# A change to a kernel

A Trainium2 kernel in raw Bass. Each change is traced through the code before it is run; then its result is given, and at the end why.

## The inputs

From the reference program:

~~~python
D_MODEL = 1024
BATCH = 1
SEQ = 512
DEPTH = 1
HEAD_DIM = 64
HEADS_PER_GROUP = 4
DILATED_GROUPS = ((128, 1), (512, 4), (2048, 16))
N_GROUPS = len(DILATED_GROUPS)
N_ATTN_HEADS = N_GROUPS * HEADS_PER_GROUP
ATTN_WIDTH = N_ATTN_HEADS * HEAD_DIM
ATTN_OUT_WIDTH = HEADS_PER_GROUP * HEAD_DIM
ROT_DIM = HEAD_DIM // 4
ROPE_THETA = 500000.0
BLOCK = 128
POOL_WINDOWS = (2, 4, 8, 16)
POOL_GROUP_WIDTH = 128
POOL_WIDTH = len(POOL_WINDOWS) * POOL_GROUP_WIDTH
N_BRANCHES = 2
IN_WIDTH = 3 * ATTN_WIDTH + POOL_WIDTH + N_BRANCHES * D_MODEL
D_FF = 2816
RMS_EPS = 1e-6
DEPTH_2 = 2
CHUNK = 64
N_MIXERS = 2
N_HEADS = 16
HEAD_DIM_2 = D_MODEL // N_HEADS
IDX_HEADS = 8
IDX_DIM = 64
TOPK_MAX = 256
Q_BLOCK = 128
ROPE_THETA_2 = 10000.0
SSM_GROUP = 16
N_GROUPS_2 = D_MODEL // SSM_GROUP
SSM_STATE = 64
CONV_W = 3
EPS = 1e-6
NEG = -1e30
N_ATTN = (DEPTH_2 + 1) // 2
N_SSM = DEPTH_2 // 2
IN_COLS = 3 * D_MODEL + IDX_HEADS * IDX_DIM + IDX_DIM + IDX_HEADS
def setup_inputs(seed=0):
    out = dict(first_inputs(seed))
    for name, value in second_inputs(seed + 1).items():
        if name != "x":
            out[name + "_2"] = value
    return out
def setup_inputs(seed=0):
    import zlib
    import numpy as np
    out = dict(_drawn_inputs(seed))
    spreads = {}
    factors = {'ffn1_norm': 5.332,
     'mix_norm': 5.013,
     'pool_scale': 5.573,
     'ffn2_norm': 6.749,
     'norm_mix_2': 8.0,
     'norm_ffn_2': 6.393,
     'attn_q_gain_2': 8.0,
     'attn_k_gain_2': 8.0,
     'ssm_a_re_2': 64.0,
     'ssm_a_im_2': 35.64,
     'ssm_log_dt_2': 43.32,
     'ssm_b_re_2': 46.888,
     'ssm_b_im_2': 48.896,
     'ssm_c_re_2': 46.64,
     'ssm_c_im_2': 51.92,
     'ffn_conv_b_2': 6.872}
    for name, (base, spread) in spreads.items():
        noise = np.random.default_rng([zlib.crc32(name.encode()), seed]).standard_normal(out[name].shape)
        drawn = base * np.exp(spread * noise) if base else spread * noise
        out[name] = __import__('jax').numpy.asarray(drawn.astype(out[name].dtype))
    for name, factor in factors.items():
        out[name] = (out[name] * factor).astype(out[name].dtype)
    return out
~~~

## The kernel

This version passes the check below. Parts that the changes do not touch are left out, as marked.

~~~python
from contextlib import ExitStack
import numpy as np
import concourse.bass as bass
from concourse import mybir
F32 = mybir.dt.float32
I32 = mybir.dt.int32
ALU = mybir.AluOpType
ACT = mybir.ActivationFunctionType
AX = mybir.AxisListType
P = 128
T = 512
D = 1024
KC = D // P
F = 2816
FC = F // P
NB = T // P
EPS = 1e-6
RING = 4
# ... lines 19 to 23 left out
HALF = T // 2
# ... lines 25 to 33 left out
TOPK = min(256, T // 4)
ROUNDS = TOPK // 8
# ... lines 36 to 41 left out
CONST = {}
def shape_constants():
# ... lines 44 to 61 left out
    cos, sin = np.ones((P, T)), np.zeros((P, T))
# ... lines 63 to 71 left out
    first = band & (kj >= P)
# ... lines 73 to 101 left out
VROWS = {}
VTILES = 6
def vector_rows():
    at = 0
# ... lines 106 to 116 left out
def vector_columns(inputs):
    rows = np.zeros((VTILES * P, P), np.float32)
    def put(at, x):
        x = np.asarray(x).reshape(-1, P)
        rows[at:at + x.shape[0]] = x
# ... lines 122 to 127 left out
    for name in ("attn_q_gain_2", "attn_k_gain_2"):
        gain = np.asarray(inputs[name]).reshape(2, HD // 2)
        put(VROWS[name], np.tile(gain, (2, 1)))
        put(VROWS[name + " swapped"], np.tile(gain[::-1], (2, 1)))
# ... lines 132 to 152 left out
def ffn_events(k):
# ... lines 154 to 156 left out
    for q in range(KC // 2):
        events += [("down", q, name) for name in ("P1", "P6", "P7", "P5", "slot0", "slot1", "P2", "P4", "P3")]
# ... lines 159 to 168 left out
COPIES0 = running([FC + (KC // 2 if k in STRASSEN_DOWN else 0) for k in range(4)])
IN_COPIES0 = running([len(x) * (NP - 1) for x in INNER])
QUADS0 = running([Q_UP[k] + (KC // 2 * Q_DOWN if k in STRASSEN_DOWN else 0) for k in range(4)])
# ... lines 172 to 178 stand in the diff
          ("ffn3", FFN_SLOTS[3], FFN_TILES[3])]
SLOT0, TILE0 = {}, {}
_n = _e = 0
# ... lines 182 to 188 left out
def slot_frees():
    frees = {}
    def put(n, e):
        frees[n] = e
# ... lines 193 to 210 left out
    for s in range(6 + 8):
        put(n + s, e + 7 * s + 7)
    n, e = n + 14, e + 7 * 14
    for s in range(2):
        put(n + s, e + 2 * s + 2)
    n, e = n + 2, e + 4
    for s in range(3):
        put(n + s, e + 16)
    n, e = n + 3, e + 16
    for s in range(4):
        put(n + s, e + 7 * s + 7)
    n, e = SLOT0["mix2"], TILE0["mix2"]
    put(n, e + 2)
    put(n + 1, e + 4)
    put(n + 2, e + 5)
    n, e = n + 3, e + 6
# ... lines 227 to 235 stand in the diff
        put(n + s, e + 7 * s + 7)
    n, e = SLOT0["ssm"], TILE0["ssm"]
    for w in range(2):
        put(n + w, e + GLU["plain", 1, w])
    for b in range(1, 4):
        for w in range(2):
            put(n + 2 * b + w, e + GLU[b, w, "P3"])
# ... lines 243 to 253 left out
def build(nc, a, out, stop=None):
    ctx = ExitStack()
    with ctx:
        def sb(name, shape, dt=F32):
            return ctx.enter_context(nc.sbuf_tensor(name, shape, dt))
        def sem(name):
            return ctx.enter_context(nc.semaphore(name))
        xT = sb("xT", [P, KC, T])
        hT = sb("hT", [P, KC, T])
# ... lines 263 to 269 left out
        sq = sb("sq", [P, 2, T])
# ... lines 271 to 273 left out
        act_t = sb("act_t", [P, 4, T])
        phase = sb("phase", [P, 24576])
        extra = sb("extra", [P, 3 * P])
        ps = ctx.enter_context(nc.psum_tensor("ps", [P, 8, T], F32))
        def C(name, rows=P):
            lo, hi = CONST[name]
            return const[0:rows, lo:hi]
# ... lines 281 to 299 left out
        u2 = sb("u2", [P, 2, HALF])
# ... lines 301 to 361 left out
        w_loaded = [sem(f"w_loaded{i}") for i in range(RING)]
        tile_done = sem("tile_done")
# ... lines 364 to 380 left out
        cond_done = sem("cond_done")
        ada_step = sem("ada_step")
        mod_done = sem("mod_done")
# ... lines 384 to 395 stand in the diff
        o_copied = sem("first_output_products_copied")
        o_quad = sem("output_quadrant_steps")
        s_scores = sem("scores1")
        s_soft = sem("soft1")
        s_sum = sem("sum1")
# ... lines 401 to 430 left out
        def slot_wait(pe, n):
            pe.wait_ge(w_loaded[n % RING], 16 * (n // RING + 1))
        def load_slot(sp, n, src, dst_cols=None):
            if n >= RING:
                sp.wait_ge(tile_done, FREES[n - RING])
            _, c, w = src.shape
            dst = ring[:, n % RING, 0:c * w].rearrange("p (c w) -> p c w", c=c)
            sp.dma_start(dst, src).then_inc(w_loaded[n % RING], 16)
# ... lines 439 to 461 left out
        def wtile(n, c, chunks, lo, hi):
            width = {KC: WCOL, FC // 2: WCOL}[chunks]
            return ring[:, n % RING, c * width + lo:c * width + hi]
        def h_before(norm):
            return KC * (norm - (norm > 3))
        def down_pe(pe, k, after_half=None):
# ... lines 468 to 470 left out
            for q in range(4):
                for s in range(2):
                    slot_wait(pe, nd + 2 * q + s)
# ... lines 474 to 490 left out
        def up_blocks(n):
            x = ring[:, n % RING, 0:SLOT_W].rearrange("p (j c x) -> p j c x", j=2, c=KC // 2)
            return x[:, 0, :, 0:P], x[:, 1, :, 0:P], x[:, 0, :, P:], x[:, 1, :, P:]
# ... lines 494 to 496 left out
        def mixes(n, chunks):
            x = ring[:, n % RING, SLOT_W:].rearrange("p (s c x) -> p s c x", s=3, c=KC // 2)
            return x[:, 0, 0:chunks], x[:, 1, 0:chunks], x[:, 2, 0:chunks]
        def left_of(blocks, sums):
            a11, a12, a21, a22 = blocks
            s1, s2, s4 = sums
            return {"P1": a11, "P2": a12, "P3": s4, "P4": a22, "P5": s1, "P6": s2, "P7": a21}
        COMBINED_AT = {"P5": 1, "P6": 2, "P7": 3, "P3": 4}
        def combine(pool, i, blocks, sums):
            a11, a12, a21, a22 = blocks
            s1, s2, s4 = sums
            pool.tensor_tensor(s1, a21, a22, ALU.add).then_inc(combined, 1)
            pool.wait_ge(combined, i + 1)
            pool.tensor_tensor(s2, s1, a11, ALU.subtract).then_inc(combined, 1)
            pool.tensor_tensor(a21, a11, a21, ALU.subtract).then_inc(combined, 1)
            pool.wait_ge(combined, i + 2)
            pool.tensor_tensor(s4, a12, s2, ALU.subtract).then_inc(combined, 1)
# ... lines 514 to 519 left out
        def combine_pool(pool, k):
            n0, e0 = SLOT0[f"ffn{k}"], TILE0[f"ffn{k}"]
            for p in range(NP):
                for w in range(2):
                    n = n0 + 2 * p + w
                    pool.wait_ge(w_loaded[n % RING], 16 * (n // RING + 1))
# ... lines 526 to 540 left out
        T1_AT, T2_AT, T3_AT, T4_AT = 1, 2, 3, 4
        MIXED_OF = {"P5": T1_AT, "P6": T2_AT, "P7": T3_AT, "P4": T4_AT}
        def h_mix_dve(dve, k):
            i, h0 = 4 * k, h_before(NORM_OF_FFN[k])
            lo, hi = slice(0, KC // 2), slice(KC // 2, KC)
            b11, b12, b21, b22 = (hT[:, c, t * HALF:(t + 1) * HALF] for c in (lo, hi) for t in range(2))
            t1, t2, t4 = (hx[:, s] for s in range(3))
# ... lines 548 to 568 left out
        def h_inner_mix(dve, k, w, name):
            b11, b12, b21, b22 = inner_right(w)
            t1, t2, t4 = inner_sums(k, w)[0]
# ... lines 572 to 587 left out
        def h_inner_last_pool(pool, k):
            b11, b12, b21, b22 = inner_right(4)
            t1, t2, t4 = inner_sums(k, 4)[0]
# ... lines 591 to 598 left out
        def strassen_up_pe(pe, k):
            n0, e0 = SLOT0[f"ffn{k}"], TILE0[f"ffn{k}"]
            norm, h0 = NORM_OF_FFN[k], h_before(NORM_OF_FFN[k])
            right = {"P1": lambda c: hT[:, c, 0:HALF], "P2": lambda c: hT[:, KC // 2 + c, 0:HALF],
# ... lines 603 to 605 left out
            def inner(p, w, name):
                b11, b12, b21, b22 = inner_right(w)
                t1, t2, t4 = inner_sums(k, w)[0]
                tokens = {"P1": b11, "P2": b21, "P3": b22, "P4": t4, "P5": t1, "P6": t2, "P7": b12}[name]
                left = left_of(inner_left(k, p, w), inner_sums(k, w)[1])[name]
# ... lines 611 to 639 left out
            for p in range(NP):
                bank_of["P4"] = 0 if p else 2
                for w, name in pair_steps(k, p):
# ... lines 643 to 666 left out
                    left = left_of(up_blocks(n), mixes(n, KC // 2))[name]
# ... lines 668 to 674 left out
        def strassen_down_pe(pe, k, between=None):
            n0 = SLOT0[f"ffn{k}"] + FC
            x0 = KC * NORM_OF_FFN[k]
            def right(name, r):
                b11, b12, b21, b22 = (gT[:, (4 * r + j) * HALF:(4 * r + j + 1) * HALF] for j in range(4))
                return {"P1": b11, "P2": b21, "P3": b22, "P4": gx(r, 2), "P5": gx(r, 0), "P6": gx(r, 1), "P7": b12}[name]
            for q in range(KC // 2):
                bank_of = {name: 4 * (q % 2) + b for name, b in
                           (("P1", 0), ("P2", 0), ("P6", 1), ("P7", 2), ("P4", 2), ("P5", 3), ("P3", 3))}
                for half, names in enumerate((("P1", "P6", "P7", "P5"), ("P2", "P4", "P3"))):
                    for g, (lo, hi) in enumerate(GROUPS):
# ... lines 686 to 688 left out
                        for name in names:
# ... lines 690 to 715 left out
                            left = left_of(down_blocks(n, hi - lo), mixes(n, hi - lo))[name]
# ... lines 717 to 852 left out
        def strassen_silu_act(act, k, after=lambda p: None):
# ... lines 854 to 897 left out
        def strassen_silu_dve(dve, k, after=lambda p: None):
# ... lines 899 to 936 left out
        def strassen_down_act(act, k, after=lambda q: None):
# ... lines 938 to 946 left out
        def strassen_residual_dve(dve, k, factor, add=None):
# ... lines 948 to 1024 left out
        def residual_dve(dve, n, tile, bank_of, factor, after=None, squares=True):
# ... lines 1026 to 1040 left out
        def sum_columns(pe, src, at, first, last, step=1, moving=None):
# ... lines 1042 to 1166 left out
        def shift_act(act, n, first, shift, after=None):
# ... lines 1168 to 1209 left out
        def out_combine_pool(pool, at, n, q, steps=range(4)):
# ... lines 1211 to 1226 left out
        def out_mix_dve(dve, at, c, b11, b12, b21, b22, t1, t2, t4, steps=range(4)):
# ... lines 1228 to 1317 left out
        def swap_halves_act(act, dst, src, signal):
            for part in range(4):
                to, of = part * 32, (part ^ 1) * 32
                act.activation(dst[to:to + 32], src[of:of + 32], ACT.Copy).then_inc(signal, 1)
# ... lines 1322 to 1324 left out
        PRODUCTS = ("P1", "P6", "P7", "P5", "P2", "P4", "P3")
# ... lines 1326 to 1383 left out
            def gemm(out, n, t, src, chunks=KC, first=None):
                for c in range(chunks):
                    if first is not None:
                        first(c)
                    mm = pe.matmul(out, wtile(n, c, KC, t * P, (t + 1) * P), src(c),
                                   start=(c == 0), stop=(c == chunks - 1))
                mm.then_inc(tile_done, 1)
# ... lines 1391 to 1575 left out
        def mix1_act(act):
# ... lines 1577 to 1584 left out
            def first(s, bank):
# ... lines 1586 to 1648 left out
        def mix1_dve(dve):
            lo, hi = slice(0, KC // 2), slice(KC // 2, KC)
            b11, b12, b21, b22 = (hT[:, c, t * HALF:(t + 1) * HALF] for c in (lo, hi) for t in range(2))
            t1, t2, t3, t4 = (token_mix[:, n] for n in range(4))
# ... lines 1653 to 1659 left out
            def quad_step(s, step, banks, c12, c21, c22):
                u = u2[:, s % 2, :]
                dve.wait_ge(tile_done, e1 + E_SLOTS + 7 * s + (2, 3, 4, 6, 7)[step - 1])
                if step == 1:
                    dve.wait_ge(m_copied, s + 1)
                    ins = dve.tensor_tensor(u, u, ps[:, banks[1], 0:HALF], ALU.add)
                elif step == 2:
                    dve.wait_ge(m_quad, 5 * s + 1)
                    ins = dve.tensor_tensor(c22, u, ps[:, banks[2], 0:HALF], ALU.add)
                elif step == 3:
                    dve.wait_ge(m_quad, 5 * s + 2)
                    ins = dve.tensor_tensor(c22, c22, ps[:, banks[3], 0:HALF], ALU.add)
                elif step == 4:
                    ins = dve.tensor_tensor(c21, u, ps[:, banks[2], 0:HALF], ALU.add)
                else:
                    ins = dve.tensor_tensor(c12, u, ps[:, banks[3], 0:HALF], ALU.add)
# ... lines 1676 to 1683 left out
                dve.tensor_tensor(out, of(x), of(C("cos")), ALU.mult).then_inc(roped, 1)
                dve.wait_ge(swapped, 4 * (t + 1))
                dve.tensor_tensor(turned, turned, C("sin"), ALU.mult).then_inc(roped, 1)
                dve.wait_ge(roped, 3 * t + 2)
                dve.tensor_tensor(out, out, of(turned), ALU.add).then_inc(roped, 1)
            for s in range(6):
                base = 4 if s % 2 == 0 else 0
                banks = (base, base + 1, base + 2, base + 3)
                c12, c21, c22 = (projected[s % 2][:, j * HALF:(j + 1) * HALF] for j in (1, 2, 3))
# ... lines 1693 to 1788 left out
            for m in range(KC):
# ... lines 1790 to 1792 left out
                dve.tensor_tensor(act_t[:, m % 2, :], ps[:, m % 2, :], gates[KC + m], ALU.mult).then_inc(s_merge, 1)
# ... lines 1794 to 1810 left out
        def mix1_pool(pool):
            for s in range(6 + 8):
                n = n1 + 3 + s
                a11, a12, a21, a22 = up_blocks(n)
                s1w, s2w, s4w = mixes(n, KC // 2)
                pool.wait_ge(w_loaded[n % RING], 16 * (n // RING + 1))
                pool.tensor_tensor(s1w, a21, a22, ALU.add).then_inc(m_combined, 1)
                pool.wait_ge(m_combined, 4 * s + 1)
                pool.tensor_tensor(s2w, s1w, a11, ALU.subtract).then_inc(m_combined, 1)
                pool.tensor_tensor(a21, a11, a21, ALU.subtract).then_inc(m_combined, 1)
                pool.wait_ge(m_combined, 4 * s + 2)
                pool.tensor_tensor(s4w, a12, s2w, ALU.subtract).then_inc(m_combined, 1)
# ... lines 1823 to 1886 left out
        def tables_act(act):
            act.wait_ge(s_ang, 8)
            act.activation(C("sin"), C("cos"), ACT.Sin, scale=C("half_sign")).then_inc(s_sin, 1)
            act.activation(C("cos"), C("cos"), ACT.Abs).then_inc(s_sin, 1)
            act.wait_ge(s_sin, 2)
            act.activation(C("cos"), C("cos"), ACT.Sin, bias=C("half_pi"), scale=-1.0).then_inc(s_sin, 1)
        r2 = Region()
        qk2 = r2.take(16 * T).rearrange("p (j t) -> p j t", j=16)
        v2 = r2.take(NB * D).rearrange("p (i d) -> p i d", i=NB)
        r_index = r2.at
        index_qk = r2.take(5 * T)
        iqk = index_qk.rearrange("p (j t) -> p j t", j=5)
        score = r2.take(SALL)
        work = r2.take(SALL)
# ... lines 1901 to 1906 stand in the diff
        nm2 = r2.take(6)
        sum2 = r2.take(6)
        r_gained = r2.at
        gained = [r2.take(T) for _ in range(4)]
        out_mix2 = phase[:, r_gained:r_gained + 3 * (KC // 2) * HALF].rearrange("p (s c t) -> p s c t", s=3, c=KC // 2)
        assert r_gained + 3 * (KC // 2) * HALF <= 24576
        def heads_right(name, c):
            return {"P1": qk2[:, c, 0:HALF], "P2": qk2[:, KC // 2 + c, 0:HALF],
# ... lines 1915 to 1922 stand in the diff
        assert V_DONE[-1] == 12
        FILLERS = [*range(1, 9), *range(10, 18), *range(19, 27)]
        rbuf = (acc, rs)
        weight_rows = sq[0:IDX, 0, :]
        evac2 = sem("proj2_evacuated")
# ... lines 1928 to 1930 left out
        s_hlog = sem("head_logarithms")
        roped2 = sem("index_roped")
        s_logit = sem("index_logits")
# ... lines 1934 to 1938 left out
        s_ss = sem("head_squares")
        s_hroot = sem("head_inverse_roots")
        s_hn = sem("head_norms")
        s_hswap = sem("head_halves_swapped")
        s_hrope = sem("head_roped")
# ... lines 1944 to 1953 left out
        def mix2_loads(sp):
            w = feat(a["attn_w_in_2"][0])
            for s in range(2):
                load_slot(sp, n2 + s, w[:, :, 3 * D + s * WCOL:3 * D + (s + 1) * WCOL])
            load_slot(sp, n2 + 2, w[:, :, 3 * D + IDX * HD:3 * D + IDX * HD + HD + IDX])
            for s in (8, 9, 10, *range(8), 11):
                load_slot(sp, n2 + (3 + s - 8 if 8 <= s < 11 else 6 + s if s < 8 else 14), w[:, :, s * WCOL:(s + 1) * WCOL])
            wo = feat(a["attn_w_out_2"][0])
            for s in range(4):
# ... lines 1963 to 1968 stand in the diff
            hn = h_before(4)
            def gemm(out, n, t, src, first=None):
                for c in range(KC):
                    if first is not None:
                        first(c)
                    mm = pe.matmul(out, wtile(n, c, KC, t * P, (t + 1) * P), src(c),
                                   start=(c == 0), stop=(c == KC - 1))
                mm.then_inc(tile_done, 1)
            for t in range(4):
                if t % 2 == 0:
                    slot_wait(pe, n2 + t // 2)
                gemm(ps[:, t, :], n2 + t // 2, t % 2, lambda c: hT[:, c, :],
                     first=(lambda c: pe.wait_ge(h_ready, hn + c + 1)) if t == 0 else None)
            slot_wait(pe, n2 + 2)
            pe.wait_ge(swapped2, 4 * 2)
            wk = ring[:, (n2 + 2) % RING, 0:KC * (HD + IDX)].rearrange("p (c w) -> p c w", c=KC)
# ... lines 1985 to 1993 left out
            def v_half(half):
                k, part = half // 2, half % 2
                s, i = k // 4, k % 4
                if part == 0:
                    if i == 0:
                        slot_wait(pe, n2 + 3 + s)
                    if k < 3:
                        pe.wait_ge(swapped2, 4 * (3 + k))
                    else:
                        pe.wait_ge(evac2, C2_V if k == 3 else C2_V + k - 3)
# ... lines 2004 to 2015 left out
            for y, (i, x) in enumerate(LOGITS):
                if y >= 4:
                    pe.wait_ge(s_relu, y - 3)
                rows_of = slice((x % 2) * HD, (x % 2 + 1) * HD)
                pe.matmul(ps[:, 4 + y % 4, 0:(i + 1) * P], iqk[rows_of, x // 2, i * P:(i + 1) * P],
                          iqk[rows_of, 4, 0:(i + 1) * P], start=True, stop=True).then_inc(s_logit, 1)
                for _ in range(V_HALVES[y]):
                    v_half(half)
# ... lines 2024 to 2056 stand in the diff
                n = FILLERS.index(st)
                i, c = 1 + n // KC, n % KC
                if c == 0:
                    pe.wait_ge(evac2, C2_V3 + i)
                mm = pe.matmul(ps[:, 7, 0:256], hT[:, c, i * P:(i + 1) * P], wtile(n2 + 14, c, KC, 0, 256),
                               start=(c == 0), stop=(c == KC - 1))
# ... lines 2063 to 2068 stand in the diff
                    if i == 0:
                        pe.wait_ge(s_hn, 9 + pair)
                    if u >= 2:
                        pe.wait_ge(s_mask2, 3 * (u - 2) + 2)
# ... lines 2073 to 2077 left out
                filler(st)
                if 2 <= st < NU2 + 2:
                    u, (pair, i) = st - 2, UNITS2[st - 2]
# ... lines 2081 to 2089 left out
                if st >= 3:
# ... lines 2091 to 2095 left out
                    if pair == 6:
                        pe.wait_ge(evac2, C2_V3 + 4)
# ... lines 2098 to 2104 left out
            outputs_pe(pe, 1, n2 + 15, 4 * KC, heads_right, lambda c: pe.wait_ge(s_o2, c + 1))
        def mix2_act(act):
            for t in range(4):
                act.wait_ge(tile_done, e2 + t + 1)
                if t >= 2:
                    act.wait_ge(roped2, 3 * (t - 2) + 3)
                act.activation(act_t[:, t % 2, :], ps[:, t % 4, :], ACT.Copy).then_inc(evac2, 1)
                swap_halves_act(act, act_t[:, 2 + t % 2, :], ps[:, t % 4, :], swapped2)
            act.wait_ge(tile_done, e2 + 5)
            act.activation(weight_rows, ps[HD:HD + IDX, 0, :], ACT.Copy, scale=IDX ** -0.5).then_inc(s_wrows, 1)
            act.wait_ge(roped2, 9)
            for half in range(2):
                act.activation(act_t[half * HD:(half + 1) * HD, 0, :], ps[0:HD, 0, :], ACT.Copy).then_inc(evac2, 1)
            for part in range(4):
                to, of = part * 32, (1 - part % 2) * 32
                act.activation(act_t[to:to + 32, 2, :], ps[of:of + 32, 0, :], ACT.Copy).then_inc(swapped2, 1)
            act.wait_ge(tile_done, e2 + E2_W + 1)
            act.activation(wi, ps[:, 1, 0:NB * IDX], ACT.Copy).then_inc(evac2, 1)
            for n, name in enumerate(("attn_q_gain_2", "attn_k_gain_2")):
                act.activation(gained[2 * n], C("cos"), ACT.Copy, scale=vec(name, 0)).then_inc(s_gained, 1)
                act.activation(gained[2 * n + 1], C("sin"), ACT.Copy, scale=vec(name + " swapped", 0)).then_inc(s_gained, 1)
            def v_copy(k):
                act.wait_ge(tile_done, e2 + E2_V + k + 1)
                act.activation(v2[:, k % 4, k // 4 * 256:(k // 4 + 1) * 256], ps[:, (k + 2) % 4, 0:256], ACT.Copy)\
                    .then_inc(evac2, 1)
# ... lines 2130 to 2132 left out
            for y, (i, x) in enumerate(LOGITS):
                w = (i + 1) * P
                act.wait_ge(s_logit, y + 1)
                if y >= 4:
                    act.wait_ge(s_idx, y - 3)
                act.activation(act_t[:, y % 4, 0:w], ps[:, 4 + y % 4, 0:w], ACT.Relu, scale=HD ** -0.5)\
                    .then_inc(s_relu, 1)
                for k in range(V_DONE[y - 1] if y else 2, V_DONE[y]):
                    v_copy(k)
            act.wait_ge(s_idx, len(LOGITS))
            def logarithm(v):
# ... lines 2144 to 2174 stand in the diff
                    u, (pair, i) = st - 2, UNITS2[st - 2]
                    w = (i + 1) * P
                    act.wait_ge(s_t2, u + 1)
                    if u >= 2:
                        act.wait_ge(s_pv2, u - 1)
                    act.activation(pt2[u % 2][:, 0, 0:w], ps[:, 4, 0:w], ACT.Copy).then_inc(s_tca, 1)
                if st < NU2:
                    u, (pair, i) = st, UNITS2[st]
# ... lines 2183 to 2185 left out
                    for s in range(2):
                        x, o = soft2[u % 3][:, s, 0:(i + 1) * P], 2 * (u % 3) + s
                        act.activation(x, x, ACT.Exp, bias=nm2[:, o:o + 1], scale=HD ** -0.5,
                                       accum_out=sum2[:, o:o + 1]).then_inc(s_exp2, 1)
                if st >= 3 and UNITS2[st - 3][1] == NB - 1:
                    pair = UNITS2[st - 3][0]
                    act.wait_ge(s_pv2, st - 2)
                    act.activation(qk2[:, pair, :], ps[:, 6, :], ACT.Copy).then_inc(s_o2, 1)
                if st in FILLERS[KC - 1::KC]:
                    last_v_copy(1 + FILLERS.index(st) // KC)
        def mix2_dve(dve):
            dve.wait_ge(s_sin, 3)
            for t in range(5):
                dve.wait_ge(evac2, t + 1 if t < 4 else 6)
                dve.tensor_tensor(iqk[:, t, :], act_t[:, t % 2, :], C("cos"), ALU.mult).then_inc(roped2, 1)
                dve.wait_ge(swapped2, 4 * (t + 1))
                dve.tensor_tensor(act_t[:, 2 + t % 2, :], act_t[:, 2 + t % 2, :], C("sin"), ALU.mult).then_inc(roped2, 1)
                dve.wait_ge(roped2, 3 * t + 2)
                dve.tensor_tensor(iqk[:, t, :], iqk[:, t, :], act_t[:, 2 + t % 2, :], ALU.add).then_inc(roped2, 1)
# ... lines 2205 to 2207 left out
            def top_round(i, n):
                values = row(work if n else score, i)
                if n:
                    dve.wait_ge(s_top, top_of[i])
                dve.max(top8[:, i, :], values).then_inc(s_top, 1)
                dve.wait_ge(s_top, top[0] + 1)
                dve.match_replace(row(work, i), top8[:, i, :], values, GONE).then_inc(s_top, 1)
                top[0] += 2
                top_of[i] = top[0]
            def choose(i):
                dve.wait_ge(s_top, top_of[i])
                dve.tensor_scalar(row(bias2, i), row(work, i), GONE, BIG, ALU.not_equal, ALU.mult).then_inc(s_bias, 1)
            dve.tensor_copy(bias2[:, 0:P], C("admissible")).then_inc(s_adm, 1)
            dve.wait_ge(evac2, C2_V)
            for y, (i, x) in enumerate(LOGITS):
                dst = row(score, i)
                dve.wait_ge(s_relu, y + 1)
                relu, w = act_t[:, y % 4, 0:(i + 1) * P], wi[:, i * IDX + x:i * IDX + x + 1]
# ... lines 2226 to 2236 left out
                if i < 3:
                    top_round(3, x if i == 2 else IDX + x)
            choose(3)
            dve.wait_ge(s_adm, NB)
# ... lines 2241 to 2266 stand in the diff
                dve.wait_ge(s_o2, d + 1)
# ... lines 2268 to 2273 stand in the diff
                    u = st - 1
                    o = 2 * (u % 3)
                    dve.wait_ge(s_exp2, 2 * (u + 1))
                    dve.reciprocal(sum2[:, o:o + 2], sum2[:, o:o + 2]).then_inc(s_inv2, 1)
                if st < NU2:
                    u, (pair, i) = st, UNITS2[st]
# ... lines 2280 to 2290 left out
                if st >= 2:
                    u, (pair, i) = st - 2, UNITS2[st - 2]
# ... lines 2293 to 2295 left out
                        dve.wait_ge(s_pv2, u - 1)
                    dve.tensor_copy(pt2[u % 2][:, 1, 0:w], ps[:, 5, 0:w]).then_inc(s_tcd, 1)
            mix_heads(2, (2, 3))
# ... lines 2299 to 2304 stand in the diff
                    x, o = soft2[u % 3][:, s, 0:(i + 1) * P], 2 * (u % 3) + s
                    pool.tensor_scalar(x, x, sum2[:, o:o + 1], 0.0, ALU.mult, ALU.add).then_inc(s_norm2, 1)
            for q in range(KC // 2):
                out_combine_pool(pool, 1, n2 + 15 + q, q)
# ... lines 2309 to 2316 left out
        def strassen_conv_act(act, k):
            e0, p0, l = TILE0[f"ffn{k}"], FC * k, k - 2
            def first(p, w):
# ... lines 2320 to 2322 left out
                act.activation(u2[:, w, :], ps[:, 4 * w, 0:HALF], ACT.Copy).then_inc(u_copied, 1)
            def last(p, w):
                act.wait_ge(tile_done, e0 + EVENTS[k]["up", p, w, "P2"])
                if p >= 1:
                    act.wait_ge(taps, TAPS * l + 8 * (p - 1) + 2 * tap_place(p - 1, w, 0) + 2)
                act.activation(quadrants[w][:, 0:HALF], ps[:, 4 * w, 0:HALF], ACT.Copy).then_inc(last_copied, 1)
            def base(p, w, i):
# ... lines 2330 to 2334 left out
                act.activation(conv_tile(p, w, i), quadrants[w][:, i * T:(i + 1) * T], ACT.Identity,
                               bias=conv_bias(l, w, 2 * p + i), scale=conv_weight(l, 2, w, 2 * p + i))\
# ... lines 2337 to 2943 left out
                act.wait_ge(tile_done, e3 + GLU[b, w, "P1"])
# ... lines 2945 to 2949 left out
                act.wait_ge(tile_done, e3 + GLU[b, 0, "P2"])
# ... lines 2951 to 3020 left out
                dve.wait_ge(tile_done, e3 + GLU[b, w, ("P6", "P7", "P5", "P4", "P3")[step - 1]])
# ... lines 3022 to 3054 left out
                dve.wait_ge(tile_done, e3 + GLU[b, 1, "P2"])
# ... lines 3056 to 3340 left out
~~~

## The check

Each version is built for the chip and then run in the instruction-level simulator with its race detector on. The run must end, and the outputs must be finite and agree with the reference within bounds. A version can fail by a data race, a semaphore race, a deadlock, NaN or inf, wrong values, a read of memory that it has not written, or a refusal by the build. The simulator fills memory that was never written with NaN and refuses most reads of bytes that still belong to an earlier tile. The race detector takes semaphore waits and drains, with what follows from them, as order. Queue order serves between TensorE's matmuls and transposes, except in the row-tile case below; on another engine it does not order a compute instruction's write after an earlier compute instruction's read, whatever the distance. It also counts as data races, when nothing orders them, two engines on one PSUM bank and 32-partition quadrant, reads included; two matmuls from different row tiles of one tiling mode into one bank and quadrant; and two Pool instructions in which different Q7 cores both read or both write the same 16 partitions, the cores being counted from each operand's start partition. A wait on an engine's compute instruction covers its earlier compute instructions. Most reads of SBUF or PSUM bytes last written under another tensor's name are refused, padding included.

## Change 1, to the kernel above

~~~diff
--- before.py
+++ after.py
@@ -172,7 +172,9 @@
 COMBINED0 = running([COMBINED_UP[k] + (12 * (KC // 2) if k in STRASSEN_DOWN else 0) for k in range(4)])
 G_MIXED0 = running([4 * NP if k in STRASSEN_DOWN else 0 for k in range(4)])
 M1_SLOTS, M1_TILES = 3 + 6 + 8 + 2 + 3 + 4, 12 + 7 * 6 + 7 * 8 + 4 + 16 + 7 * 4
-M2_SLOTS, M2_TILES = 2 + 1 + 3 + 8 + 1 + 4, 4 + 1 + 1 + 12 + 16 + 4 + 7 * 4
+HEAD_PLAIN, HEAD_SLOTS = 2, 8
+HEAD_TILES = 2 * HEAD_PLAIN + 7 * (HEAD_SLOTS - HEAD_PLAIN)
+M2_SLOTS, M2_TILES = 2 + 1 + 3 + HEAD_SLOTS + 1 + 4, 4 + 1 + 1 + 12 + HEAD_TILES + 4 + 7 * 4
 SSM_SLOTS, SSM_TILES = 8, 4 + 3 * 2 * 7
 _order = [("ffn0", FFN_SLOTS[0], FFN_TILES[0]), ("mix1", M1_SLOTS, M1_TILES), ("ffn1", FFN_SLOTS[1], FFN_TILES[1]),
           ("mix2", M2_SLOTS, M2_TILES), ("ffn2", FFN_SLOTS[2], FFN_TILES[2]), ("ssm", SSM_SLOTS, SSM_TILES),
@@ -227,9 +229,9 @@
     for s in range(3):
         put(n + s, e + 4 * s + 4)
     n, e = n + 3, e + 12
-    for s in range(8):
-        put(n + s, e + 2 * s + 2)
-    n, e = n + 8, e + 16
+    for s in range(HEAD_SLOTS):
+        put(n + s, e + 2 * s + 2 if s < HEAD_PLAIN else e + 2 * HEAD_PLAIN + 7 * (s - HEAD_PLAIN) + 7)
+    n, e = n + HEAD_SLOTS, e + HEAD_TILES
     put(n, e + 4)
     n, e = n + 1, e + 4
     for s in range(4):
@@ -384,12 +386,12 @@
         evac1 = sem("proj1_evacuated")
         swapped = sem("halves_swapped")
         roped = sem("roped")
-        m_mixed = sem("tokens1_combined")
+        m_mixed = sem("mixer_tokens_combined")
         v_chunks = sem("values1_chunks")
-        m_combined = sem("weights1_combined")
-        m_copied = sem("first_products1_copied")
-        m_quad = sem("quadrant1_steps")
-        m_last = sem("first_quadrants1_copied")
+        m_combined = sem("mixer_weights_combined")
+        m_copied = sem("mixer_first_products_copied")
+        m_quad = sem("mixer_quadrant_steps")
+        m_last = sem("mixer_first_quadrants_copied")
         m_gexp = sem("gate1_exponentials")
         o_mixed = sem("mixer_outputs_combined")
         o_combined = sem("output_weights_combined")
@@ -1901,6 +1903,9 @@
         bias2 = r2.take(SALL)
         soft2 = [phase[:, r_index:][:, j * 2 * T:(j + 1) * 2 * T].rearrange("p (s k) -> p s k", s=2) for j in range(3)]
         pt2 = [r2.take(2 * T).rearrange("p (s k) -> p s k", s=2) for _ in range(2)]
+        head_parts = [x.rearrange("p s k -> p (s k)") for x in pt2]
+        head_mix = [iqk[:, 2 * n:2 * n + 2, :].rearrange("p j (h t) -> p (j h) t", h=2) for n in range(2)] \
+            + [qk2[:, 14:16, :].rearrange("p j (h t) -> p (j h) t", h=2), v2[:, :, 3 * HALF:]]
         wi = r2.take(NB * IDX)
         top8 = r2.take(NB * 8).rearrange("p (i k) -> p i k", i=NB)
         mx2 = r2.take(6)
@@ -1915,8 +1920,13 @@
                     "P3": qk2[:, KC // 2 + c, HALF:], "P4": out_mix2[:, 2, c], "P5": out_mix2[:, 0, c],
                     "P6": out_mix2[:, 1, c], "P7": qk2[:, c, HALF:]}[name]
         e2, n2 = TILE0["mix2"], SLOT0["mix2"]
-        E2_W, E2_V, E2_QK, E2_V3, E2_OUT = 5, 6, 18, 34, 38
-        C2_V, C2_QK, C2_V3 = 7, 19, 51
+        E2_W, E2_V, E2_QK = 5, 6, 18
+        E2_PARTS = E2_QK + 2 * HEAD_PLAIN
+        E2_V3 = E2_QK + HEAD_TILES
+        E2_OUT = E2_V3 + 4
+        C2_V, C2_QK, C2_SQ = 7, 19, 19 + 4 * HEAD_PLAIN
+        C2_V3 = C2_SQ + 2 * (HEAD_SLOTS - HEAD_PLAIN)
+        T_MIXED0, T_COMBINED0, T_COPIED0, T_QUAD0, T_LAST0 = 4, 4 * 14, 14, 5 * 14, 6
         LOGITS = [(i, x) for i in (3, 2, 1) for x in range(IDX)]
         V_HALVES = [0, 1] * 4 + [0, 2] * 8
         V_DONE = [(4 + sum(V_HALVES[:y + 1])) // 2 for y in range(len(LOGITS))]
@@ -1963,6 +1973,10 @@
                 load_slot(sp, n2 + 15 + s, wo[:, :, s * WCOL:(s + 1) * WCOL])
         UNITS2 = [(pair, i) for pair in range(H2 // 2) for i in range(NB)]
         NU2 = len(UNITS2)
+        def head_bank(s, k):
+            return (4 * s - 4 + k) % 6
+        def head_step(s, step):
+            return 5 * (s - HEAD_PLAIN) + step
         def head2(base, h):
             return qk2[(h % 2) * HD:(h % 2 + 1) * HD, base + h // 2, :]
         def mix2_pe(pe):
@@ -2024,33 +2038,82 @@
                     half += 1
             pe.wait_ge(s_relu, len(LOGITS))
             def last_values(i):
-                if i == 0:
-                    slot_wait(pe, n2 + 14)
-                pe.wait_ge(evac2, C2_QK + 2 * (12 + i) + 2)
-                pe.wait_ge(s_hswap, 4 * (13 + i))
+                slot_wait(pe, n2 + 14)
+                pe.wait_ge(m_quad, T_QUAD0 + head_step(HEAD_SLOTS - 2, 5))
                 for c in range(KC):
-                    mm = pe.matmul(ps[:, i, 0:256], hT[:, c, i * P:(i + 1) * P], wtile(n2 + 14, c, KC, 0, 256),
+                    mm = pe.matmul(ps[:, 4, 0:256], hT[:, c, i * P:(i + 1) * P], wtile(n2 + 14, c, KC, 0, 256),
                                    start=(c == 0), stop=(c == KC - 1))
                 mm.then_inc(tile_done, 1)
-            for t in range(17):
-                if t == 16:
-                    last_values(0)
-                if t < 16:
-                    if t % 2 == 0:
-                        slot_wait(pe, n2 + 6 + t // 2)
-                    if t >= 4:
-                        pe.wait_ge(evac2, C2_QK + 2 * (t - 4) + 2)
-                        pe.wait_ge(s_hswap, 4 * (t - 3))
+            def sum_squares(v):
+                if v < 2 * HEAD_PLAIN:
+                    pe.wait_ge(evac2, C2_QK + 2 * v + 1)
+                else:
+                    pe.wait_ge(evac2, C2_SQ + v - 2 * HEAD_PLAIN + 1)
+                if v >= 2:
+                    pe.wait_ge(s_hlog, v - 1)
+                pe.matmul(ps[:, 6 + v % 2, :], C("head_ones"), sq[:, v % 2, :], start=True, stop=True)\
+                    .then_inc(s_ss, 1)
+            right = {"P1": lambda c: hT[:, c, 0:HALF], "P2": lambda c: hT[:, KC // 2 + c, 0:HALF],
+                     "P3": lambda c: hT[:, KC // 2 + c, HALF:], "P4": lambda c: head_mix[3][:, c, :],
+                     "P5": lambda c: head_mix[0][:, c, :], "P6": lambda c: head_mix[1][:, c, :],
+                     "P7": lambda c: head_mix[2][:, c, :]}
+            def head_bank_free(s, name):
+                if s == 2:
+                    if name in ("P7", "P5"):
+                        t = ("P7", "P5").index(name)
+                        pe.wait_ge(evac2, C2_QK + 2 * t + 2)
+                        pe.wait_ge(s_hswap, 4 * (t + 1))
+                    return
+                if name in ("P1", "P6"):
+                    j = ("P1", "P6").index(name)
+                    if s == 3:
+                        pe.wait_ge(evac2, C2_QK + 2 * (2 + j) + 2)
+                        pe.wait_ge(s_hswap, 4 * (3 + j))
                     else:
-                        pe.wait_ge(evac2, C2_V + (11 if t == 0 else 12))
-                    gemm(ps[:, t % 4, :], n2 + 6 + t // 2, t % 2, lambda c: hT[:, c, :])
-                if 1 <= t <= 16:
-                    v = t - 1
-                    pe.wait_ge(evac2, C2_QK + 2 * v + 1)
-                    if v >= 2:
-                        pe.wait_ge(s_hlog, v - 1)
-                    pe.matmul(ps[:, 4 + v % 2, :], C("head_ones"), sq[:, v % 2, :], start=True, stop=True)\
-                        .then_inc(s_ss, 1)
+                        pe.wait_ge(m_quad, T_QUAD0 + head_step(s - 2, 4 + j))
+                elif name == "P7":
+                    pe.wait_ge(m_last, T_LAST0 + s - HEAD_PLAIN)
+                elif name == "P5":
+                    pe.wait_ge(m_quad, T_QUAD0 + head_step(s - 1, 1))
+            def head_part(s, name):
+                n = n2 + 6 + s
+                if name == "P1":
+                    slot_wait(pe, n)
+                if name == "P2":
+                    pe.wait_ge(m_copied, T_COPIED0 + s - HEAD_PLAIN + 1)
+                if name == "P4":
+                    pe.wait_ge(m_quad, T_QUAD0 + head_step(s, 2))
+                if name == "P3":
+                    pe.wait_ge(m_quad, T_QUAD0 + head_step(s, 3))
+                if name in COMBINED_AT:
+                    pe.wait_ge(m_combined, T_COMBINED0 + 4 * (s - HEAD_PLAIN) + COMBINED_AT[name])
+                if s == HEAD_PLAIN and name in MIXED_OF:
+                    pe.wait_ge(m_mixed, T_MIXED0 + MIXED_OF[name])
+                left = left_of(up_blocks(n), mixes(n, KC // 2))[name]
+                bank = head_bank(s, {"P1": 0, "P2": 0, "P6": 1, "P7": 2, "P4": 2, "P5": 3, "P3": 3}[name])
+                for c in range(KC // 2):
+                    mm = pe.matmul(ps[:, bank, 0:HALF], left[:, c], right[name](c),
+                                   start=(name in ("P1", "P6", "P7", "P5") and c == 0), stop=(c == KC // 2 - 1),
+                                   skip_group_check=True)
+                mm.then_inc(tile_done, 1)
+            for t in range(2 * HEAD_PLAIN):
+                if t % 2 == 0:
+                    slot_wait(pe, n2 + 6 + t // 2)
+                pe.wait_ge(evac2, C2_V + (11 if t == 0 else 12))
+                gemm(ps[:, t % 4, :], n2 + 6 + t // 2, t % 2, lambda c: hT[:, c, :])
+                if t >= 1:
+                    sum_squares(t - 1)
+            for s in range(HEAD_PLAIN, HEAD_SLOTS):
+                for name in PRODUCTS:
+                    head_bank_free(s, name)
+                    head_part(s, name)
+                    if name == "P6":
+                        if s > HEAD_PLAIN:
+                            sum_squares(2 * s - 2)
+                        sum_squares(2 * s - 1)
+            last_values(0)
+            sum_squares(2 * HEAD_SLOTS - 2)
+            sum_squares(2 * HEAD_SLOTS - 1)
             def filler(st):
                 if st not in FILLERS:
                     return
@@ -2063,6 +2126,8 @@
                 if c == KC - 1:
                     mm.then_inc(tile_done, 1)
             pe.wait_ge(evac2, C2_V3 + 1)
+            pe.wait_ge(m_quad, T_QUAD0 + head_step(HEAD_SLOTS - 1, 5))
+            pe.wait_ge(m_last, T_LAST0 + HEAD_SLOTS - HEAD_PLAIN)
             for st in range(NU2 + 3):
                 if st < NU2:
                     u, (pair, i) = st, UNITS2[st]
@@ -2144,31 +2209,60 @@
                 act.wait_ge(s_ss, v + 1)
                 if v >= 2:
                     act.wait_ge(s_hn, v - 1)
-                act.activation(rbuf[v % 2][:, :], ps[:, 4 + v % 2, :], ACT.Ln, bias=C("eps"),
+                act.activation(rbuf[v % 2][:, :], ps[:, 6 + v % 2, :], ACT.Ln, bias=C("eps"),
                                scale=1.0 / HD).then_inc(s_hlog, 1)
             def inverse_root(v):
                 act.wait_ge(s_hlog, v + 1)
                 act.activation(rbuf[v % 2][:, :], rbuf[v % 2][:, :], ACT.Exp, scale=-0.5).then_inc(s_hroot, 1)
-            for t in range(17):
-                paired = t >= 2 and t % 2 == 0
-                if paired:
-                    logarithm(t - 2)
-                if t < 16:
-                    act.wait_ge(tile_done, e2 + E2_QK + t + 1)
-                    if t >= 2:
-                        act.wait_ge(s_ss, t - 1)
-                    act.activation(sq[:, t % 2, :], ps[:, t % 4, :], ACT.Square).then_inc(evac2, 1)
-                    act.activation(qk2[:, t, :], ps[:, t % 4, :], ACT.Copy).then_inc(evac2, 1)
-                    if t >= 4:
-                        act.wait_ge(s_hrope, 3 * (t - 4) + 3)
-                    swap_halves_act(act, act_t[:, t % 4, :], ps[:, t % 4, :], s_hswap)
-                if paired:
-                    logarithm(t - 1)
-                    inverse_root(t - 2)
-                    inverse_root(t - 1)
+            def head_half(s, j):
+                return head_parts[s % 2][:, j * T:(j + 1) * T]
+            def head_square(s, j):
+                v = 2 * s + j
+                act.wait_ge(s_ss, v - 1)
+                act.activation(sq[:, v % 2, :], head_half(s, j), ACT.Square).then_inc(evac2, 1)
+            def head_swap(s, j):
+                v = 2 * s + j
+                act.wait_ge(s_hrope, 3 * (v - 4) + 3)
+                swap_halves_act(act, act_t[:, v % 4, :], head_half(s, j), s_hswap)
+            for t in range(2 * HEAD_PLAIN):
+                if t == 2:
+                    logarithm(0)
+                act.wait_ge(tile_done, e2 + E2_QK + t + 1)
+                if t >= 2:
+                    act.wait_ge(s_ss, t - 1)
+                act.activation(sq[:, t % 2, :], ps[:, t % 4, :], ACT.Square).then_inc(evac2, 1)
+                act.activation(qk2[:, t, :], ps[:, t % 4, :], ACT.Copy).then_inc(evac2, 1)
+                swap_halves_act(act, act_t[:, t % 4, :], ps[:, t % 4, :], s_hswap)
+                if t == 2:
+                    logarithm(1)
+                    inverse_root(0)
+                    inverse_root(1)
+            for s in range(HEAD_PLAIN, HEAD_SLOTS + 1):
+                if s > HEAD_PLAIN:
+                    act.wait_ge(m_quad, T_QUAD0 + head_step(s - 1, 5))
+                    head_square(s - 1, 0)
+                    head_square(s - 1, 1)
+                if s < HEAD_SLOTS:
+                    act.wait_ge(tile_done, e2 + E2_PARTS + 7 * (s - HEAD_PLAIN) + 1)
+                    if s >= HEAD_PLAIN + 2:
+                        act.wait_ge(m_quad, T_QUAD0 + head_step(s - 2, 5))
+                    act.activation(u2[:, s % 2, :], ps[:, head_bank(s, 0), 0:HALF], ACT.Copy).then_inc(m_copied, 1)
+                if s > HEAD_PLAIN:
+                    head_swap(s - 1, 0)
+                    head_swap(s - 1, 1)
+                logarithm(2 * s - 2)
+                logarithm(2 * s - 1)
+                if s < HEAD_SLOTS:
+                    act.wait_ge(tile_done, e2 + E2_PARTS + 7 * (s - HEAD_PLAIN) + 5)
+                    if s >= HEAD_PLAIN + 2:
+                        act.wait_ge(s_hrope, 3 * (2 * s - 3) + 3)
+                    act.activation(head_parts[s % 2][:, 0:HALF], ps[:, head_bank(s, 0), 0:HALF], ACT.Copy)\
+                        .then_inc(m_last, 1)
+                inverse_root(2 * s - 2)
+                inverse_root(2 * s - 1)
             def last_v_copy(i):
                 act.wait_ge(tile_done, e2 + E2_V3 + i + 1)
-                act.activation(v2[:, i, 3 * 256:], ps[:, 7 if i else 0, 0:256], ACT.Copy).then_inc(evac2, 1)
+                act.activation(v2[:, i, 3 * 256:], ps[:, 7 if i else 4, 0:256], ACT.Copy).then_inc(evac2, 1)
             last_v_copy(0)
             for st in range(NU2 + 3):
                 if 2 <= st < NU2 + 2:
@@ -2241,26 +2335,74 @@
             for n in range(ROUNDS):
                 top_round(2, n)
             choose(2)
-            for n in range(ROUNDS):
-                top_round(1, n)
-            choose(1)
+            def last_rounds(first, count):
+                for n in range(first, min(first + count, ROUNDS)):
+                    top_round(1, n)
+                    if n == ROUNDS - 1:
+                        choose(1)
             def head_norm(v):
                 dve.wait_ge(s_hroot, v + 1)
                 dve.wait_ge(s_hrope, 3 * v + 3)
                 dve.tensor_tensor(qk2[:, v, :], qk2[:, v, :], rbuf[v % 2][:, :], ALU.mult).then_inc(s_hn, 1)
             dve.wait_ge(s_gained, 4)
-            for t in range(17):
-                if t < 16:
-                    cos, sin = gained[0:2] if t < KC else gained[2:4]
+            def head_rope(t):
+                cos, sin = gained[0:2] if t < KC else gained[2:4]
+                if t < 2 * HEAD_PLAIN:
+                    x = qk2[:, t, :]
                     dve.wait_ge(evac2, C2_QK + 2 * t + 2)
-                    dve.tensor_tensor(qk2[:, t, :], qk2[:, t, :], cos, ALU.mult).then_inc(s_hrope, 1)
-                    dve.wait_ge(s_hswap, 4 * (t + 1))
-                    dve.tensor_tensor(act_t[:, t % 4, :], act_t[:, t % 4, :], sin, ALU.mult).then_inc(s_hrope, 1)
-                    dve.wait_ge(s_hrope, 3 * t + 2)
-                    dve.tensor_tensor(qk2[:, t, :], qk2[:, t, :], act_t[:, t % 4, :], ALU.add).then_inc(s_hrope, 1)
-                if t >= 2 and t % 2 == 0:
-                    head_norm(t - 2)
-                    head_norm(t - 1)
+                else:
+                    x = head_parts[t // 2 % 2][:, t % 2 * T:(t % 2 + 1) * T]
+                    dve.wait_ge(m_quad, T_QUAD0 + head_step(t // 2, 5))
+                    dve.wait_ge(m_last, T_LAST0 + t // 2 - HEAD_PLAIN + 1)
+                dve.tensor_tensor(qk2[:, t, :], x, cos, ALU.mult).then_inc(s_hrope, 1)
+                dve.wait_ge(s_hswap, 4 * (t + 1))
+                dve.tensor_tensor(act_t[:, t % 4, :], act_t[:, t % 4, :], sin, ALU.mult).then_inc(s_hrope, 1)
+                dve.wait_ge(s_hrope, 3 * t + 2)
+                dve.tensor_tensor(qk2[:, t, :], qk2[:, t, :], act_t[:, t % 4, :], ALU.add).then_inc(s_hrope, 1)
+            def head_quad(s, step):
+                u, bank = u2[:, s % 2, :], lambda k: ps[:, head_bank(s, k), 0:HALF]
+                c12, c21, c22 = (head_parts[s % 2][:, j * HALF:(j + 1) * HALF] for j in (1, 2, 3))
+                dve.wait_ge(tile_done, e2 + E2_PARTS + 7 * (s - HEAD_PLAIN) + (2, 3, 4, 6, 7)[step - 1])
+                if step == 1:
+                    dve.wait_ge(m_copied, T_COPIED0 + s - HEAD_PLAIN + 1)
+                    ins = dve.tensor_tensor(u, u, bank(1), ALU.add)
+                elif step == 2:
+                    dve.wait_ge(m_quad, T_QUAD0 + head_step(s, 1))
+                    ins = dve.tensor_tensor(c22, u, bank(2), ALU.add)
+                elif step == 3:
+                    dve.wait_ge(m_quad, T_QUAD0 + head_step(s, 2))
+                    ins = dve.tensor_tensor(c22, c22, bank(3), ALU.add)
+                elif step == 4:
+                    ins = dve.tensor_tensor(c21, u, bank(2), ALU.add)
+                else:
+                    ins = dve.tensor_tensor(c12, u, bank(3), ALU.add)
+                ins.then_inc(m_quad, 1)
+            head_rope(0)
+            head_rope(1)
+            last_rounds(0, 5)
+            head_rope(2)
+            head_norm(0)
+            head_norm(1)
+            head_rope(3)
+            for s in range(HEAD_PLAIN, HEAD_SLOTS):
+                at = 5 + 4 * (s - HEAD_PLAIN)
+                head_quad(s, 1)
+                last_rounds(at, 1)
+                if s > HEAD_PLAIN:
+                    head_rope(2 * s - 2)
+                head_quad(s, 2)
+                last_rounds(at + 1, 1)
+                head_quad(s, 3)
+                last_rounds(at + 2, 1)
+                if s > HEAD_PLAIN:
+                    head_rope(2 * s - 1)
+                head_quad(s, 4)
+                last_rounds(at + 3, 1)
+                head_quad(s, 5)
+                head_norm(2 * s - 2)
+                head_norm(2 * s - 1)
+            head_rope(2 * HEAD_SLOTS - 2)
+            head_rope(2 * HEAD_SLOTS - 1)
             dve.wait_ge(s_bias, 3)
             def mix_heads(c, steps):
                 d = KC // 2 + c
@@ -2268,6 +2410,9 @@
                 out_mix_dve(dve, 1, c, qk2[:, c, 0:HALF], qk2[:, c, HALF:], qk2[:, d, 0:HALF], qk2[:, d, HALF:],
                             out_mix2[:, 0, c], out_mix2[:, 1, c], out_mix2[:, 2, c], steps)
             for st in range(NU2 + 2):
+                if st == 1:
+                    head_norm(2 * HEAD_SLOTS - 2)
+                    head_norm(2 * HEAD_SLOTS - 1)
                 if st >= 24:
                     mix_heads((st - 24) // 4, ((st - 24) % 4,))
                 if 1 <= st <= NU2:
@@ -2299,6 +2444,27 @@
             mix_heads(3, range(4))
             outputs_dve(dve, 1, 5, e2 + E2_OUT, lambda m: shift_of(0, 2, m))
         def mix2_pool(pool):
+            lo, hi = slice(0, KC // 2), slice(KC // 2, KC)
+            b11, b12, b21, b22 = (hT[:, c, t * HALF:(t + 1) * HALF] for c in (lo, hi) for t in range(2))
+            t1, t2, t3, t4 = head_mix
+            pool.wait_ge(s_logit, len(LOGITS))
+            pool.tensor_tensor(t1, b12, b11, ALU.subtract).then_inc(m_mixed, 1)
+            pool.wait_ge(m_mixed, T_MIXED0 + T1_AT)
+            pool.tensor_tensor(t2, b22, t1, ALU.subtract).then_inc(m_mixed, 1)
+            pool.tensor_tensor(t3, b22, b12, ALU.subtract).then_inc(m_mixed, 1)
+            pool.wait_ge(m_mixed, T_MIXED0 + T2_AT)
+            pool.tensor_tensor(t4, b21, t2, ALU.subtract).then_inc(m_mixed, 1)
+            for s in range(HEAD_PLAIN, HEAD_SLOTS):
+                n, i = n2 + 6 + s, 4 * (s - HEAD_PLAIN)
+                a11, a12, a21, a22 = up_blocks(n)
+                sum1, sum_all, sum4 = mixes(n, KC // 2)
+                pool.wait_ge(w_loaded[n % RING], 16 * (n // RING + 1))
+                pool.tensor_tensor(sum1, a21, a22, ALU.add).then_inc(m_combined, 1)
+                pool.wait_ge(m_combined, T_COMBINED0 + i + 1)
+                pool.tensor_tensor(sum_all, sum1, a11, ALU.subtract).then_inc(m_combined, 1)
+                pool.tensor_tensor(a21, a11, a21, ALU.subtract).then_inc(m_combined, 1)
+                pool.wait_ge(m_combined, T_COMBINED0 + i + 2)
+                pool.tensor_tensor(sum4, a12, sum_all, ALU.subtract).then_inc(m_combined, 1)
             for u, (pair, i) in enumerate(UNITS2):
                 pool.wait_ge(s_inv2, u + 1)
                 for s in range(2):
~~~

### Trace

1. The hunks, in order.
 - Tile counts: HEAD_TILES = 2·2 + 7·6 = 46. FREES uses 2 tiles for each plain slot and 7 for each Strassen slot.
 - m_mixed, m_combined, m_copied, m_quad and m_last are renamed and reused in mix2.
 - Views: head_parts lies over pt2. head_mix lies over iqk tiles 0..3, qk2 tiles 14 and 15, and v2 columns 768 up.
 - Offsets: E2_*, C2_* and T_*. Helpers: head_bank and head_step.
 - PE: four plain tiles, then six Strassen slots. Head squares move to banks 6 and 7, last_values(0) to bank 4, and two waits precede attention.
 - ACT: first-product copies, squares, swaps and logarithms are reordered.
 - DVE: quadrant steps are mixed with ropes, norms and top-k rounds. Norms 14 and 15 move to st == 1.
 - Pool: token mixes and weight mixes are added.

2. Counts. Slot s = 2 frees at e+4+7 = e+11 and s = 7 at e+46, matching E2_PARTS = 22 and E2_V3 = 64. ACT increments evac2 eight times from 19 to 27 = C2_SQ, then once for each of v = 4..15, giving 39 = C2_V3. For v = 4, `C2_SQ + v - 2 * HEAD_PLAIN + 1` is 28. These agree.

3. Semaphore bases. The mix1 Pool loop `for s in range(6 + 8)` with four increments gives 56 = T_COMBINED0. The mix1 waits `m_quad, 5*s+1` and `m_copied, s+1` fit 70 and 14 over 14 slots. The lines that would settle m_mixed = 4 and m_last = 6 are left out; four token mixes and six projection slots fit them.

4. Algebra. `up_blocks` gives a11, a12 (high contraction half), a21 (high output half) and a22. Pool forms t1 = b12−b11, t2 = b22−t1, t3 = b22−b12, t4 = b21−t2. The steps give c22 = P1+P6+P7+P5, c21 = P1+P6+P7+P4 and c12 = P1+P6+P5+P3, with c11 = P1+P2. P2, P4 and P3 run without start after P1, P7 and P5 in the same banks. The Trainium skill's PSUM page says such a matmul adds where the earlier one set the bits, and each bank holds one group, so no other start clears them. The quadrants fill columns 0..1023 of head_parts: tile 2s, then tile 2s+1.

5. Are the PSUM banks free?
 - s = 2 uses banks 4, 5, 0, 1. Banks 4 and 5 are free after `s_relu, len(LOGITS)`. P7 on bank 0 waits for evac2 21 and s_hswap 4; P5 on bank 1 waits for 23 and 8.
 - s = 3 uses 2, 3, 4, 5. P1 and P6 wait for plain tiles 2 and 3. P7 on bank 4 waits for m_last 7, ACT's last read of s = 2's bank. P5 on bank 5 waits for step (2,1).
 - s = 4 uses 0, 1, 2, 3. P1 waits for step (2,4) and P6 for (2,5), the last readers.
 - s = 7 uses 0, 1, 2, 3, by the same rule.
 - last_values(0) on bank 4 waits for step (6,5); s = 6 holds k = 2 there, last read by step 4.
 - Attention waits for step (7,5), m_last 12 and evac2 40, covering banks 0 to 4. The evac2 wait also covers the logarithms of banks 6 and 7, which ACT issues earlier, so the filler on bank 7 is ordered.

6. Are P4 and P3 written over a bank still being read? P4 waits for step 2, the read of bank k = 2; P3 waits for step 3, the read of k = 3; P2 waits for m_copied. All closed.

7. Weight slots. Pool waits for w_loaded, then `m_combined` i+1 before it overwrites a21, and i+2 before sum4. P5, P6, P7 and P3 wait for 1, 2, 3 and 4. The next load waits for all seven products, which include P3, so Pool's reads are covered too.

8. Token-mix memory. Pool's `s_logit, 24` covers PE's last reads of iqk. v_copy k = 0..11 writes v2 columns 0..767 only, clear of t4. last_v_copy(0) writes columns 768 up after tile_done 65, past every P4. head_rope(14) overwrites t3 only after step (7,5), which followed P3 of s = 7. soft2 covers t1 and t2; its first writer needs attention scores, which PE issues later. The views merge evenly: steps 512 and 256, count 4.

9. head_parts reuse at s = 4. ACT writes c11 after s_hrope 18, rope 5. DVE writes c22 after its own rope(5), whose third instruction waited for the first; rope(5) also waited for s_hswap 24, which covers ACT's squares and swaps of s = 2. At the end, does ACT's pt2[0] write race with a DVE read? It waits for s_t2. The lines between are left out, but Pool's normalising waits for s_inv2, issued after norms 14 and 15, which wait for s_hrope 48. Closed on the printed chain.

10. u2, sq, rbuf and act_t. u2[s%2] waits for step (s−2,5). Square v waits for s_ss v−1. Logarithm v waits for s_hn v−1, so norm v−2 has read rbuf. Swap v waits for rope v−4. Bank 6+v%2 is rewritten only after s_hlog v−1.

11. Deadlock, s = 2. ACT copies P1 and waits for s_ss 3 and 4. PE sends sum_squares(3) after P6, needing s_hlog 2, already issued. DVE norms 0 and 1 need roots 0 and 1, given at ACT t = 2. ACT copies the first quadrant after P2, then issues roots 2 and 3; DVE's five steps, then norms 2 and 3, follow.

12. s = 3: ACT waits for (2,5), squares 4 and 5 with s_ss 3 and 4, copies P1, then swaps. rope(4) follows step 1 and needs that swap only. Norm 4 needs root 4, after m_last 8, which needs only P2. s = 4: the c11 write needs rope 5, issued during s = 3. s = 8: squares 14 and 15, swaps, then logarithms need s_hn 13 and 14, given at the end of DVE's s = 7. Attention's first pair needs s_hn 9, norm 8, done at s = 5; norms 14 and 15 come at st = 1, while pair 6 needs 15 only at st = 24. No cycle appears.

13. Top-k. ROUNDS = 16. Rounds 0..4 run first, 5..8 at s = 2, 9..12 at s = 3, 13..15 at s = 4, where `choose(1)` runs once; later calls are empty. `s_bias, 3` still precedes the reuse of score.

14. No fault was found. The riskiest new access is the reuse of head_parts across ACT and DVE, closed by `s_hrope, 3 * (2 * s - 3) + 3` and rope's s_hswap wait. Doubt rests on the unseen mix1 counts and on Strassen rounding under the large q and k gains. The forecast is that the version passes.

Verdict before the run: it passes the check (chance of passing: 84 in 100).

### Result

The version failed with a data race.

~~~text
RaceCondition: Single-core race (core 0)
READ(phase) without proper synchronization with prior op WRITE(phase) which is Activation instruction #579, but this READ is only synchronized with Activation instructions through #578.
Prior Instruction I-11541 : ACT Activation wait:S[tile_done]>=865 out=[dt.float32@phase_set+18688:[[24576, 128], [1, 256]]] in=[dt.float32@ps_set+2048:[[4096, 128], [1, 256]], 0, 1, 0] func=ActivationFunctionType.Copy  update:S[mixer_first_quadrants_copied]++1
Current Instruction I-11548 : ACT Activation wait:S[head_squares]>=3 out=[dt.float32@sq_set:[[1024, 128], [1, 512]]] in=[dt.float32@phase_set+18688:[[24576, 128], [1, 512]], 0, 1, 0] func=ActivationFunctionType.Square  update:S[proj2_evacuated]++1
~~~

## Trying a fix

The message names two ACT instructions. I-11541 (#579) copies bank 4, 256 columns, to phase column 18688: the first-quadrant copy of slot 2, `head_bank(2, 0)` = 4. I-11548 squares 512 columns from 18688 and waits for head_squares 3, so it is v = 4, `head_square(2, 0)`, in the pass s = 3. Before it, ACT waits only for `head_step(s - 1, 5)`. DVE's five steps never wait for `m_last`, so that wait orders columns 256..1023 but not 0..255, which ACT wrote itself; queue order on ACT does not serve. The added `head_square(s - 1, 0)` lacks the wait that `head_rope` has. A repair must supply `m_last` 6 + s - 2 before the squares. Placed there, it also serves the two later swaps and every slot.

~~~diff
--- before.py
+++ after.py
@@ -2241,4 +2241,5 @@
                 if s > HEAD_PLAIN:
                     act.wait_ge(m_quad, T_QUAD0 + head_step(s - 1, 5))
+                    act.wait_ge(m_last, T_LAST0 + s - HEAD_PLAIN)
                     head_square(s - 1, 0)
                     head_square(s - 1, 1)
~~~

In pass s the slots 2 to s - 1 have given s - 2 copies, so the count names exactly the copy that is read. ACT issued it in the previous pass, so the wait cannot deadlock. Other printed reads by the same engine, in roots, quadrant steps, ropes and norms, have their waits. The remaining risk is T_LAST0 = 6, which rests on left-out lines, and a later fault that this race hid. Chance of passing: 85 in 100.

The patched version passed the check.

The run confirms that the missing `m_last` wait was the fault, in the simulator only, as the patched version was not run on a chip. The patch cures it: ACT waits for its own copy, and nothing of the change is given up. "ACT waits only for `head_step(s - 1, 5)`" is false: `act.wait_ge(s_ss, v - 1)` and the roots' `act.wait_ge(s_hlog, v + 1)` also come before the square, but neither covers the copy. "A repair must supply `m_last`" is too strict: a drain on ACT, or a wait on a later ACT instruction such as the roots' `s_hroot`, would cover the copy too.

## Why change 1 failed

By the check, queue order on ACT does not make its own write complete before its later read; a wait or a drain must cover it. Before the change the squares and swaps read `ps` after `tile_done`.

Chip: unclear. The Trainium skill's VectorE page measured stale same-engine reads, which one intervening DVE op removed. Here two `inverse_root` activations intervene, so stale data is unlikely; this is inferred from DVE to ACT (not run).

The trace in hindsight. Step 12 passed over the fault. Its words "ACT waits for (2,5), squares 4 and 5 with s_ss 3 and 4" are true, but it used those waits only to look for a deadlock and did not ask whether step 5 made the whole tile ready. Step 9 tested the reuse of head_parts at s = 4, a write after earlier reads, and never asked what orders the first read after ACT's own write of c11. Step 10 listed the square's `s_ss` wait but did not ask about the square's source.

Step 12 also says that rope(4) "needs that swap only"; it waits for m_quad 75 and m_last 7 as well. That does not alter its deadlock finding, and the patched version ran to its end. Step 14 named no fault, and its forecast that the version passes was wrong.

To carry over. When the source of a read changes, list the writer of each part of the new source and find a completion wait or a drain that covers each write before the read. On any engine but TensorE this includes the reader's own earlier writes.
